# A change to a kernel

A Trainium2 kernel in raw Bass. Each change is traced through the code before it is run; then its result is given, and at the end why.

## The inputs

From the reference program:

~~~python
D_MODEL = 1024
BATCH = 1
SEQ = 512
DEPTH = 2
N_MEM = 256
XA_HEADS = 4
XA_HD = D_MODEL // XA_HEADS
W_A = D_MODEL
H_A = 8
HD_A = W_A // H_A
CONV_A = 4
C_RG = 8.0
W_B = D_MODEL // 2
POOL_WINDOWS = (2, 4, 8, 16)
G_B = len(POOL_WINDOWS)
HD_B = W_B // G_B
IN_AB = 2 * W_A + W_B
OUT_AB = W_A + W_B
CONV_C = 31
D_FF = 3 * D_MODEL
CONV_F = 3
EPS = 1e-6
N_EVEN = (DEPTH + 1) // 2
N_ODD = DEPTH // 2
DEPTH_2 = 1
GRID_W = 64
HEAD_DIM = 64
RWKV_HEADS = 8
RWKV_WIDTH = RWKV_HEADS * HEAD_DIM
DECAY_RANK = 64
ICLR_RANK = 64
GATE_RANK = 128
NA_HEADS = 8
NA_WIDTH = NA_HEADS * HEAD_DIM
NA_MAX_WIN_ROWS = 8
NA_WIN_COLS = 16
N_GROUPS = 4
EXPERTS_PER_GROUP = 8
N_EXPERTS = N_GROUPS * EXPERTS_PER_GROUP
D_EXPERT = 256
TOP_K_IN_GROUP = 2
RMS_EPS = 1e-6
GN_EPS = 64e-5
NEG_INF = -1e30
RWKV_COLS = 3 * RWKV_WIDTH + 2 * DECAY_RANK + 2 * ICLR_RANK + GATE_RANK
NA_COLS = 3 * NA_WIDTH
GATE_COLS = 2 * D_MODEL
IN_COLS = RWKV_COLS + NA_COLS + GATE_COLS
def setup_inputs(seed=0):
    out = dict(first_inputs(seed))
    for name, value in second_inputs(seed + 1).items():
        if name != "x":
            out[name + "_2"] = value
    return out
def setup_inputs(seed=0):
    import zlib
    import numpy as np
    out = dict(_drawn_inputs(seed))
    spreads = {}
    factors = {'a_gate_x_b': 4.694,
     'a_gate_a_b': 8.0,
     'c_b_pw1': 3.386,
     'c_ln_b': 3.149,
     'xa_norm': 4.07,
     'xa_mem_norm': 2.908,
     'lnx_g_2': 2.937,
     'lnx_b_2': 6.447,
     'q_gain_2': 8.0,
     'k_gain_2': 8.0,
     'rpb_2': 7.654,
     'b_gate_2': 8.0,
     'b_router_group_2': 46.943,
     'b_router_expert_2': 3.135}
    for name, (base, spread) in spreads.items():
        noise = np.random.default_rng([zlib.crc32(name.encode()), seed]).standard_normal(out[name].shape)
        drawn = base * np.exp(spread * noise) if base else spread * noise
        out[name] = __import__('jax').numpy.asarray(drawn.astype(out[name].dtype))
    for name, factor in factors.items():
        out[name] = (out[name] * factor).astype(out[name].dtype)
    return out
~~~

## The kernel

This version passes the check below. Parts that the changes do not touch are left out, as marked.

~~~python
import itertools
import math
from contextlib import ExitStack
import numpy as np
import concourse.bass as bass
from concourse import mybir
F32 = mybir.dt.float32
F32R = mybir.dt.float32r
U8 = mybir.dt.uint8
U32 = mybir.dt.uint32
ALU = mybir.AluOpType
ACT = mybir.ActivationFunctionType
AX_X = mybir.AxisListType.X
P = 128
D = 1024
S = 512
# ... lines 17 to 28 left out
HEAD = 64
# ... lines 30 to 39 left out
WIDE, ROWS_AHEAD = 4, 3
LOADS_FIRST = 7
NO_ROW = 1 << 16
LEVELS = 6
QUARTER = 32
C_GROUPS = 5
# ... lines 46 to 64 left out
    at, n = {}, 0
    for key, _, _ in _vector_names():
        at[key] = n
# ... lines 68 to 70 left out
        at[key] = n
        n += taps * width // P
    for key in ("q_gain", "k_gain"):
        at[key] = n
# ... lines 75 to 137 left out
def _conv_taps(w):
    p = np.arange(P)
    rows = np.zeros((P, KT, 4, C_GROUPS), np.float32)
# ... lines 141 to 155 left out
    at, n = {}, 0
    for k, v in arrays.items():
        at[k] = (n, v.shape[1])
# ... lines 159 to 164 left out
    def mark(self, *event):
        self.count += self.step
        assert self.value.get(event, self.count) == self.count, event
        self.value[event] = self.count
        return self.sem, self.step
    def at(self, *event):
        return self.sem, (self.value.get(event, self.step) if Line.counting else self.value[event])
# ... lines 172 to 174 left out
    def matmul(self, *args, **kw):
        return self
# ... lines 177 to 179 left out
    def then_inc(self, *args):
        return self
    def wait_ge(self, *args):
        return self
def build(nc, stream, vectors, consts, rconsts, x_in, mem_in, gates_w, group_w, lora_w,
# ... lines 185 to 193 left out
    def sb(ctx, name, shape, dt=F32):
        one = ctx.enter_context(nc.sbuf_tensor(name, shape, dt))
        over = math.prod(shape[1:]) * (1 if dt == U8 else 4) % 64
        if 0 < over <= 32:
            ctx.enter_context(nc.sbuf_tensor(f"fill{next(fill)}", [P, 8], F32))
# ... lines 199 to 209 left out
    bank = [stack.enter_context(nc.psum_tensor(f"bank{i}", [P, S], F32)) for i in range(8)]
# ... lines 211 to 296 left out
    first_half.close()
    with ExitStack() as ph:
        rc_at, n_rc = _places(_rwkv_consts())
# ... lines 300 to 308 stand in the diff
        na_score = sb(ph, "na_score", [P, 4, S])
        na_pT = sb(ph, "na_pT", [P, 4, S])
        rw_tail = sb(ph, "rw_tail", [P, 2, S])
# ... lines 312 to 314 left out
        for d in range(2):
            of_direction(d, "GA")
        for d in range(2):
            of_direction(d, "X", "LT")
        rw_rkv12 = []
        for part in range(2):
            for i in range(SLOTS):
                place_of = (i - mixers_at) % SLOTS, part
                if place_of in ((0, 1), (1, 0)):
                    rw_rkv12.append(sb(ph, f"rw_rkv{len(rw_rkv12) + 1}", [P, 3, S]))
                    of_direction(len(rw_rkv12) - 1, "U")
                else:
                    for names in {(0, 0): ("XT2",), (1, 1): ("UW",), (2, 0): ("MT2",), (2, 1): ("N", "S")}[place_of]:
# ... lines 328 to 341 stand in the diff
        rw_tokV2 = sb(ph, "rw_tok_V", [P, 2, 4, P])
        rw_up = sb(ph, "rw_lora_w", [P, 3, RW])
        rw_rkv0 = sb(ph, "rw_rkv0", [P, 3, S])
        rw_c = sb(ph, "rw_constants", [P, n_rc])
        rw_masks = sb(ph, "rw_level_masks", [P, 2 * LEVELS, HEAD], U8)
        na_qk = sb(ph, "na_qk", [P, 2, S])
        rw_omka = sb(ph, "rw_omka", [P, 4])
        for d in range(2):
            of_direction(d, "DC")
# ... lines 351 to 358 left out
    with ExitStack() as ph:
# ... lines 360 to 364 left out
        e_h_row = sb(ph, "e_h_row", [P, ROWS_AHEAD, D])
# ... lines 366 to 421 left out
    row_load = [dma_line(f"e_row_load{i}") for i in range(ROWS_AHEAD)]
# ... lines 423 to 426 left out
    def take_bank(T, name, freed_by, *event):
        b = bank_turn[0] % 7
        assert bank_of.get(name, b) == b, name
        bank_turn[0] += 1
        if bank_freed[b]:
            T.wait_ge(*bank_freed[b][0].at(*bank_freed[b][1]))
        bank_freed[b] = (freed_by, event)
        bank_of[name] = b
        return bank[b]
    def held(*name):
        return bank[bank_of[name]]
# ... lines 438 to 453 left out
    def act_split(A, m):
# ... lines 455 to 457 left out
        A.activation(ring(m)["hi"][m % SLOTS][:, :], ring(m)["raw"][m % RAW][:, :], ACT.Copy).then_inc(*w_hi.mark(m))
# ... lines 459 to 468 left out
    def matmul(T, out_ap, lhsT, rhs, first=True, last=True):
        return T.matmul(out_ap, lhsT, rhs, start=first, stop=last, skip_group_check=True)
# ... lines 471 to 474 left out
    def project(T, n, cols, c, acts, tiles, b, done, event, ready=None, width=S, rest=None):
# ... lines 476 to 487 left out
        return V.scalar_tensor_tensor(out=out_ap, in0=in0, scalar=scalar, in1=in1, op0=op0, op1=op1)
    def ts(V, out_ap, a, s1, s2, op0, op1=None):
# ... lines 490 to 498 left out
    def act_norm_tile(A, i, j, x_ready, xg_free=None, square_free=None):
# ... lines 500 to 532 left out
    def pool_norm_sums(G, i, beside=None):
# ... lines 534 to 554 left out
    def pe_norm_sums(T, i):
# ... lines 556 to 560 left out
        matmul(T, bank[7][:, :], const("ones"), square[:, (KT - 1) % 2, :], False, True).then_inc(
# ... lines 562 to 571 left out
    def pe_out(T, units, cols, acts, tiles, done, tag, i=None, ready=None, opened=None, after=None):
# ... lines 573 to 584 left out
    def act_out(A, units, cols, added, tag, i, xg_free, square_free, beside=None, after=None, taken=0):
# ... lines 586 to 597 left out
    def dve_out(V, units, cols, done, added, tag, i=None, bias=None, beside=None, after=None, taken=0):
# ... lines 599 to 615 left out
        if i is not None and i not in (6, 8):
# ... lines 617 to 744 left out
        A.activation(decay_e, decay_s, ACT.Exp, scale=-1.0).then_inc(*act_ab.mark("decay_exp"))
# ... lines 746 to 1056 left out
    def pe_xa_stage(T, l):
# ... lines 1058 to 1064 left out
        def values(u):
# ... lines 1066 to 1068 left out
            for t in range(2):
                b = take_bank(T, (l, "v", u, t), dve_xa, l, "v", u, t)
                rows = slice(t * P, (t + 1) * P)
# ... lines 1072 to 1534 left out
    def pe_second(T, first):
# ... lines 1536 to 1544 left out
        for u in range(2):
# ... lines 1546 to 1548 left out
            for t in range(4):
                rows = slice(t * P, (t + 1) * P)
# ... lines 1551 to 1565 left out
        for m in range(2 * KT):
# ... lines 1567 to 1571 left out
            if m == FIRST_AT:
                T.wait_ge(*rw_const_load.at("up"))
# ... lines 1574 to 1576 left out
    def act_second(A, first):
        A.wait_ge(*x_spilled[0].at("x"))
        for s, (name, u, c, mu) in enumerate(p_shifts):
# ... lines 1580 to 1584 left out
            A.activation(shift_target(s), p_shift[:, s % 2, :], ACT.Copy, scale=p_mu0[:, mu:mu + 1]).then_inc(
# ... lines 1586 to 1619 left out
    def dve_second(V, first):
# ... lines 1621 to 1625 left out
        ts(V, p_gain8[:, :], vcol("q_gain"), HEAD ** -0.5, None, ALU.mult).then_inc(*dve_p.mark("gain8"))
# ... lines 1627 to 1670 left out
        for m in range(2 * KT):
# ... lines 1672 to 1680 left out
            if m == FIRST_AT:
                V.wait_ge(*rw_const_load.at("up"))
                V.tensor_copy(rw_masks[:, :, :].rearrange("p m c -> p (m c)"), rw_masks_f32).then_inc(
# ... lines 1684 to 1714 left out
            yield
    def rconst(name):
        a, n = rc_at[name]
# ... lines 1718 to 1723 stand in the diff
        return ap.unsqueeze(1).to_broadcast([P, n, HEAD])
    def blocks(b, n):
        return b[:, 0:n * HEAD].rearrange("p (n c) -> p n c", c=HEAD)
    def fours(q):
        return slice(4 * q, 4 * q + 4)
    def quad(b):
        return b[:, :].rearrange("p (t c) -> p t c", t=4)
    def by_chunk(ap):
        return ap.rearrange("p (c t) -> p c t", t=CHUNK)
    def even_odd(ap):
        return ap.rearrange("p (i e) j -> p e i j", e=2)
    rw_masks_f32 = x[:, 3:5, :].rearrange("p a b -> p (a b)")[:, 0:2 * LEVELS * HEAD]
# ... lines 1736 to 1743 left out
    def wait_stored(E):
        for i in range(P_GATE + 2 * KT - STAGES, P_GATE + 2 * KT):
            E.wait_ge(*p_store[i % STAGES].at(i))
# ... lines 1747 to 1755 left out
    def sp_before_combine(Y):
        for d in range(2):
            Y.wait_ge(*pe_rw[d].at("UW", 3, 1))
# ... lines 1759 to 1769 left out
    def sp_first(Y):
# ... lines 1771 to 1773 left out
        Y.dma_start(rw_up[:, :, :], lora_w).then_inc(*rw_const_load.mark("up"))
# ... lines 1775 to 1780 left out
    def sp_mixers(Y):
# ... lines 1782 to 1795 left out
        def attention():
# ... lines 1797 to 1800 left out
            for t in range(4):
# ... lines 1802 to 1805 left out
                for half in range(2):
# ... lines 1807 to 1809 left out
                    for a in range(2):
                        for par in range(2):
                            at = 1 - a + 4 * (1 - half)
                            Y.dma_start(na_bias[a * HEAD:(a + 1) * HEAD, par, :, :],
                                        bias_na[2 * t + par, at:at + 10, :, :].rearrange("m q k -> q m k")).then_inc(
# ... lines 1815 to 1831 left out
    def pe_parts(T):
# ... lines 1833 to 1838 left out
        def spread(T, b, columns):
            for i in range(4):
                for e in range(2):
                    mm = matmul(T, b[half_rows(e), i * P:(i + 1) * P],
                                columns[:, 2 * i + e:2 * i + e + 1].to_broadcast([P, HEAD]), const("ident"))
# ... lines 1844 to 1858 left out
            T.wait_ge(*dve_kk.at("inv", t))
            mm = spread(T, b, kk_inv)
            mm.then_inc(*pe_kk.mark("inv", t))
# ... lines 1862 to 1869 stand in the diff
                b = take_bank(T, (name, t, d), by_act, name, t)
                matmul(T, b[:, :], rw_up[half_rows(d), m, t * P:(t + 1) * P], low[half_rows(d), :]).then_inc(
                    *done.mark(name, t))
            yield from steps(PREP_STEPS - 1 - d)
            b = take_bank(T, ("At", t, d), by_act, "At", t, 1)
            T.wait_ge(*by_dve.at("A", t))
# ... lines 1876 to 1881 stand in the diff
                    for q in range(2):
                        for e in range(2):
                            rows, c = half_rows(q ^ e), half_rows(2 * i + e)
                            mm = matmul(T, b[q][half_rows(e ^ cross), i * HEAD:(i + 1) * HEAD], lhs[rows, c],
                                        rhs[rows, c])
                        if i == 3:
                            mm.then_inc(*done.mark(name, t, q))
            def block_product(b, n, e, out_half, lhs, rhs):
                return matmul(T, b[half_rows(out_half), n * HEAD:(n + 1) * HEAD], lhs[half_rows(e), n, :],
# ... lines 1891 to 1900 stand in the diff
            for q in range(2):
                T.wait_ge(*by_dve.at("lak", t, q))
            for par in range(2):
                for i in range(4):
                    for e in range(2):
                        mm = matmul(T, b[half_rows(e), (4 * par + i) * HEAD:(4 * par + i + 1) * HEAD],
                                    one["U"][half_rows(e), block_at(par, e, i), :],
                                    rw_tokV[half_rows(e), i, par * HEAD:(par + 1) * HEAD])
            mm.then_inc(*done.mark("G", t))
# ... lines 1910 to 1916 stand in the diff
                    for e in range(2):
# ... lines 1918 to 1927 stand in the diff
                    T.wait_ge(*pool_rw[d].at(name, t))
                    for i in range(4):
                        mm = T.transpose(b[:, i * P:(i + 1) * P], src[:, i * P:(i + 1) * P], const("ident"))
                    mm.then_inc(*done.mark(name, t))
                T.wait_ge(*by_act.at("U", t, l))
                if l < LEVELS - 1:
                    b_x = take_bank(T, ("X", t, d, l), by_dve, "X", t, l)
                b = take_bank(T, ("XT", t, d, l), by_dve, "XT", t, l)
                for n in range(8):
                    for e in range(2):
                        if l < LEVELS - 1:
                            mx = block_product(b_x, n, e, 1 - e, XT, one["U"])
                        mm = block_product(b, n, e, e, one["U"], XT)
                if l < LEVELS - 1:
                    mx.then_inc(*done.mark("X", t, l))
                mm.then_inc(*done.mark("XT", t, l))
                yield
            T.wait_ge(*by_dve.at("XT", t, LEVELS - 1))
            T.wait_ge(*by_act.at("G", t))
            for par in range(2):
                b = take_bank(T, ("UW", t, d, par), by_act, "UW", t, par)
                for i in range(4):
                    for e in range(2):
                        mm = matmul(T, b[half_rows(e), i * P:(i + 1) * P], XT[half_rows(e), block_at(par, e, i), :],
                                    one["GA"][half_rows(e), par, i, :])
# ... lines 1953 to 1969 stand in the diff
                T.wait_ge(*(act_tail.at("y", t - 1) if t else act_norm.at(7, "root")))
            def y_within(q):
                T.wait_ge(*by_dve.at("Lrk", t, q))
# ... lines 1973 to 1991 stand in the diff
                b = take_bank(T, ("S", t, d, step), by_dve, "S", t, step)
                c = order[step]
                T.wait_ge(*by_dve.at("S", t, step - 1))
                for par in range(2):
                    hc = slice(par * HEAD, (par + 1) * HEAD)
                    mm = matmul(T, b[hc, 0:HEAD], MT[hc, c, :], one["S"][hc, c, :])
                mm.then_inc(*done.mark("S", t, step))
                if step == 1:
                    y_within(1)
            yield
            T.wait_ge(*by_dve.at("S", t, 6))
            for c in range(8):
                for par in range(2):
                    hc = slice(par * HEAD, (par + 1) * HEAD)
                    o = slice(c * CHUNK, (c + 1) * CHUNK)
                    mm = matmul(T, bank[7][hc, o], one["S"][hc, c, :], R[hc, o], False, d == 1 and c == 7)
# ... lines 2008 to 2030 left out
        def attention():
            for u in range(8):
# ... lines 2033 to 2037 left out
                for i in na_order:
                    qt, hc = 2 * half + i % 2, half_rows(i // 2)
                    b = take_bank(T, ("na_s", u, i), dve_na, "score", u, i)
                    matmul(T, b[:, :], na_qk[hc, 0, qt * P:(qt + 1) * P], na_qk[hc, 1, :]).then_inc(
# ... lines 2042 to 2058 left out
                for k in range(4):
                    T.wait_ge(*act_na.at("pT", u, k))
                    for par in range(2):
                        hc = half_rows(par)
# ... lines 2063 to 2066 left out
    def act_parts(A):
        def quarter(t):
            return [key(t)] + [direction(t, d) for d in range(2)]
        def act_identities(t, d):
            one, done = rw[d], act_rw[d]
            A.activation(one["X"][:, :, :], repeated(rconst("ident2"), 8), ACT.Copy).then_inc(*done.mark("X", t))
            if t >= 2:
                A.wait_ge(*pe_rw[d].at("UW", t - 2, 1))
            A.activation(one["XT2"][:, t % 2], repeated(rconst("ident2"), 8), ACT.Copy).then_inc(*done.mark("XT", t))
        def key(t):
# ... lines 2077 to 2086 left out
            A.activation(rw_tokV2[:, t % 2], quad(held("tokV", t)), ACT.Copy).then_inc(*act_kk.mark("tokV", t))
        def direction(t, d):
            done, by_pe, by_dve = act_rw[d], pe_rw[d], dve_rw[d]
            one = rw[d]
# ... lines 2091 to 2093 left out
            dR, dA, dH = (t2, t3, t0) if d == 0 else (t1, t0, t3)
            A.wait_ge(*by_pe.at("lw", t))
            if t:
                A.wait_ge(*pool_rw[d].at("tokB", t - 1))
            A.activation(t0, held("lw", t, d)[:, :], ACT.Sigmoid, bias=vcol(w0, t)).then_inc(*done.mark("lw", t))
            A.wait_ge(*by_pe.at("a", t))
            A.activation(t1, held("a", t, d)[:, :], ACT.Sigmoid, bias=vcol(a0, t)).then_inc(*done.mark("a", t))
            yield from steps(3)
            if t:
                A.wait_ge(*pe_rw[d].at("U", t - 1, LEVELS - 1))
                act_identities(t, d)
            yield
            A.wait_ge(*by_dve.at("cumulative", t))
# ... lines 2107 to 2118 stand in the diff
            yield from steps(PREP_STEPS - 6 - d)
            if t == 0:
                A.wait_ge(*pe_p.at("logit", 2 * KT - 1))
                act_identities(t, d)
            A.wait_ge(*by_pe.at("At", t))
            if t:
                A.wait_ge(*by_pe.at("UW", t - 1, 1))
            for par in range(2):
# ... lines 2127 to 2135 stand in the diff
            A.activation(one["GA"][:, :, :, 0:HEAD], held("G", t, d)[:, :].rearrange("p (a t c) -> p a t c", a=2, t=4),
                         ACT.Copy).then_inc(*done.mark("G", t))
            for l in range(1, LEVELS):
                A.wait_ge(*by_pe.at("U", t, l))
                A.activation(one["U"][:, :, :], blocks(held("U", t, d, l), 8), ACT.Copy).then_inc(*done.mark("U", t, l))
                yield
                if l == 3 or l == 4:
                    name = ("tokB", "tokK")[l - 3]
                    A.wait_ge(*by_pe.at(name, t))
                    if t:
# ... lines 2146 to 2152 stand in the diff
                if t:
                    A.wait_ge(*by_pe.at("y", t - 1))
                A.activation(one["UW"][:, par, :, :], quad(held("UW", t, d, par)), ACT.Copy).then_inc(
                    *done.mark("UW", t, par))
# ... lines 2157 to 2159 left out
        def tail(t):
# ... lines 2161 to 2166 left out
            A.activation(rw_tail[:, 0, :], bank[7][:, :], ACT.Copy).then_inc(*act_tail.mark("y", t))
# ... lines 2168 to 2172 left out
            A.activation(tail_root, held("tail_var", t)[:, 0:8], ACT.Sqrt, scale=1.0 / HEAD,
                         bias=const("gn_eps")).then_inc(*act_tail.mark("root", t))
            if t == 3:
                A.wait_ge(*y_reload[0].at("y"))
                for k in range(3):
                    A.activation(mix_y_hi[:, k, :], y_tile(0, k), ACT.Copy).then_inc(*act_mix.mark("y_hi", 0, k))
            for step in range(TAIL_STEPS - 2):
                yield
        def attention():
            for u in range(8):
# ... lines 2183 to 2194 left out
                for k in range(4):
                    A.wait_ge(*pe_na.at("t", u, k))
                    A.activation(na_pT[:, k, :], held("na_t", u, k)[:, :], ACT.Copy).then_inc(
# ... lines 2198 to 2204 left out
                A.activation(na_out[:, 2 * P * half:2 * P * (half + 1)], held("na_o", u)[:, 0:2 * P], ACT.Copy).then_inc(
# ... lines 2206 to 2211 left out
    def dve_parts(V):
# ... lines 2213 to 2223 left out
            V.tensor_tensor(rw_kk[:, :], rw_kk[:, :], held("kk_inv", t)[:, :], ALU.mult).then_inc(
                *dve_kk.mark("kk", t))
        def direction(t, d):
            done, by_pe, by_act = dve_rw[d], pe_rw[d], act_rw[d]
# ... lines 2228 to 2235 stand in the diff
            up, low = up_low[d]
            yield from steps(2 + d)
            V.wait_ge(*by_act.at("lw", t))
            ts(V, t0, t0, -float(np.exp(-0.5)), None, ALU.mult).then_inc(*done.mark("lw", t))
            V.wait_ge(*done.now())
            V.tensor_tensor_scan(t2, rconst("reset"), t0, 0.0, ALU.mult, ALU.add).then_inc(*done.mark("cumulative", t))
            yield
            V.wait_ge(*by_act.at("a", t))
            if t:
                V.wait_ge(*by_pe.at("tokK", t - 1))
                V.wait_ge(*pool_rw[d].at("tokB", t - 1))
            ts(V, Kh, t1, vcol("k_a", t), rw_omka[:, t:t + 1], ALU.mult, ALU.add).then_inc(*done.mark("kd0", t))
            V.wait_ge(*done.now())
            V.tensor_tensor(Kh, Kh, k_, ALU.mult).then_inc(*done.mark("kd", t))
            V.wait_ge(*done.at("cumulative", t))
            V.tensor_tensor(t3, t2, t0, ALU.subtract).then_inc(*done.mark("before", t))
            yield
            V.wait_ge(*dve_kk.at("kk", t))
            V.tensor_tensor(Bh, kk, t1, ALU.mult).then_inc(*done.mark("kka", t))
# ... lines 2255 to 2264 left out
            V.wait_ge(*by_act.at("R", t))
            V.tensor_tensor(R, R, r_, ALU.mult).then_inc(*done.mark("R", t))
            V.wait_ge(*by_act.at("A", t))
            stt(V, A_, A_, -1.0, kk, ALU.mult, ALU.mult).then_inc(*done.mark("A", t))
            yield
            V.wait_ge(*by_act.at("B", t))
            V.tensor_tensor(K, B, Kh, ALU.mult).then_inc(*done.mark("K", t))
            V.tensor_tensor(B, B, Bh, ALU.mult).then_inc(*done.mark("B", t))
            yield from steps(PREP_STEPS - 6 - d)
            for q in range(2):
                V.wait_ge(*by_pe.at("AB", t, q))
                V.wait_ge(*by_act.at("XT", t))
                V.copy_predicated(one["X"][:, fours(q), :], repeated(rw_masks[:, low, :], 4),
                                  blocks(held("AB", t, d, q), 4)).then_inc(*done.mark("X0", t, q))
# ... lines 2279 to 2303 stand in the diff
                                      blocks(held("X", t, d, l), 8)).then_inc(*done.mark("X", t, l))
                V.wait_ge(*by_pe.at("XT", t, l))
                V.copy_predicated(XT[:, :, :], repeated(rw_masks[:, 2 * l + up, :], 8),
                                  blocks(held("XT", t, d, l), 8)).then_inc(*done.mark("XT", t, l))
                yield
            yield
# ... lines 2310 to 2323 stand in the diff
            V.memset(St[:, order[0], :], 0.0).then_inc(*done.mark("S", t, -1))
            for step in range(7):
                yield
                c, c_next = order[step], order[step + 1]
                V.wait_ge(*by_pe.at("S", t, step))
                if step == 0:
                    V.wait_ge(*done.at("N", t, 1))
                V.tensor_tensor(St[:, c_next, :], held("S", t, d, step)[:, 0:HEAD], N_[:, c, :], ALU.add).then_inc(
                    *done.mark("S", t, step))
            yield
        def tail(t):
# ... lines 2335 to 2342 left out
            stt(V, yt, held("tail_sum", t)[:, :], -1.0 / HEAD, yt, ALU.mult, ALU.add).then_inc(
# ... lines 2344 to 2364 left out
        def attention():
            for u in range(8):
                yield
                for i in na_order:
                    st = na_stat[:, i, 0:4]
                    at = 2 - 2 * (i % 2)
                    rows = na_bias[:, i // 2, at:at + 8, :].rearrange("p m k -> p (m k)")
# ... lines 2372 to 2376 left out
                    V.tensor_tensor(na_score[:, i, :], held("na_s", u, i)[:, :], rows, ALU.add).then_inc(
# ... lines 2378 to 2394 left out
    def pool_parts(G):
        def quarter(t):
            return [direction(t, d) for d in range(2)]
        def pool_decays(t, d):
# ... lines 2399 to 2402 left out
            G.tensor_tensor(one["MT2"][:, t % 2], rconst("ident2").unsqueeze(1).to_broadcast([P, 8, HEAD]),
                            one["DC"][:, :].unsqueeze(2).to_broadcast([P, 8, HEAD]), ALU.mult).then_inc(
                *pool_rw[d].mark("MT", t))
        def direction(t, d):
            done, by_act, by_dve = pool_rw[d], act_rw[d], dve_rw[d]
            one = rw[d]
            Bh, Kh, ksum = one["Bh"][:, :], one["Kh"][:, :], rw_ksum[:, t % 2, :]
            dH = rw_temps[d][0 if d == 0 else 3]
            yield from steps(3 + d)
            G.wait_ge(*by_dve.at("kd", t))
            if t >= 2:
                G.wait_ge(*dve_tail.at("scaled", t - 2))
            if d == 1:
                G.wait_ge(*dve_rw[0].at("kd", t))
                G.tensor_tensor(ksum, rw[0]["Kh"][:, :], Kh, ALU.add).then_inc(*done.mark("ksum", t))
# ... lines 2418 to 2422 left out
            G.wait_ge(*by_act.at("H", t))
            G.wait_ge(*by_dve.at("K", t))
            if d == 0:
                G.wait_ge(*pool_rw[1].at("ksum", t))
            G.tensor_tensor(Kh, Kh, dH, ALU.mult).then_inc(*done.mark("tokK", t))
            G.wait_ge(*by_dve.at("B", t))
            G.tensor_tensor(Bh, Bh, dH, ALU.mult).then_inc(*done.mark("tokB", t))
# ... lines 2430 to 2453 left out
    def pe_combine(T):
# ... lines 2455 to 2469 left out
        for k in range(KT):
            if k == 2:
                T.wait_ge(*act_norm.at(8, "square", KT - 1))
                matmul(T, bank[7][:, :], const("ones"), square[:, (KT - 1) % 2, :], False, True).then_inc(
# ... lines 2474 to 2485 left out
    def act_combine(A):
        for side, name in enumerate(("o_rwkv", "o_na")):
# ... lines 2488 to 2492 left out
            for k in range(0 if side else 3, 4):
                A.activation(mix_y_hi[:, k, :], y_tile(side, k), ACT.Copy).then_inc(*act_mix.mark("y_hi", side, k))
            for half in range(2):
                if (side, half) != (0, 0):
                    act_take(A, place[(name, half)])
                if side:
                    for j in range(4 * half, 4 * half + 4):
                        A.wait_ge(*dve_mix.at("sum", j))
                        A.activation(mix_z_hi[:, j, :], mix_gate[:, j % 4, :], ACT.Copy).then_inc(
# ... lines 2502 to 2599 left out
    def sp_experts(Y):
        Y.wait_ge(*pe_mix.at("mix_x", KT - 1))
        Y.dma_start(e_c[:, :], econsts).then_inc(*e_const_load.mark("constants"))
        Y.dma_start(e_rb[:, :], router_b).then_inc(*e_const_load.mark("bias"))
        Y.wait_ge(*w_lo.at(router_unit))
        for m in range(LOADS_FIRST):
            sp_load_expert(Y, m)
# ... lines 2607 to 2612 stand in the diff
            if e_units[m][0] < N_EXPERTS:
                sp_load_expert(Y, m)
        for k in range(PAIRS + 1):
            if k < PAIRS:
# ... lines 2617 to 2631 left out
    def pe_rows_of_tile(T, j):
        T.wait_ge(*act_e.at("h", j))
        b = take_bank(T, ("rows", j), act_e, "row", j, 3)
        for t in range(4):
            mm = T.transpose(b[:, t * P:(t + 1) * P], h_tile(j)[:, t * P:(t + 1) * P], const("ident"))
        mm.then_inc(*pe_e.mark("rows", j))
    side_rows = [slice(CAP * s, CAP * (s + 1)) for s in range(2)]
    def pe_turn_rows(T, k):
        T.wait_ge(*row_load[k % ROWS_AHEAD].at(k))
# ... lines 2641 to 2720 left out
    def act_h_tile(A, j):
        if j >= 4:
            A.wait_ge(*pe_e.at("rows", j - 2))
# ... lines 2724 to 2726 left out
    def act_rows_of_tile(A, j):
        A.wait_ge(*pe_e.at("rows", j))
# ... lines 2729 to 2732 left out
    def act_turn_rows(A, k):
# ... lines 2734 to 2736 left out
        A.activation(e_h_turned[:, k % 2, 0:4, :], held("turn", k, 0)[:, :].rearrange("p (k c) -> p k c", k=4),
                     ACT.Copy).then_inc(*act_e.mark("h_turned", k, 0))
    def act_experts(A):
# ... lines 2740 to 2746 left out
        A.activation(r_g_tmp, r_g_tmp, ACT.Exp).then_inc(*act_e.mark("g_exp"))
        A.activation(r_w2, r_w2, ACT.Exp).then_inc(*act_e.mark("w2_exp"))
        A.wait_ge(*h_store.at(3))
        act_turn_rows(A, 0)
        for k in range(PAIRS + 1):
# ... lines 2752 to 2759 left out
            if k >= 1:
# ... lines 2761 to 2763 left out
                A.activation(e_y_row[:, (k - 1) % 2, 0:S], held("down", k - 1, 0)[:, :], ACT.Copy).then_inc(
                    *act_e.mark("y", k - 1))
            if k < PAIRS:
                A.wait_ge(*pe_e.at("turn_he", k))
                A.activation(e_he_turned[:, k % 2, :, :],
                             held("turn_he", k)[:, 0:2 * P].rearrange("p (k c) -> p k c", k=2), ACT.Copy).then_inc(
# ... lines 2770 to 2818 left out
        for c, one in enumerate((r_one1, r_one2)):
# ... lines 2820 to 2823 left out
        V.tensor_tensor(r_both.rearrange("p e t -> p t e"), r_choice[0], r_choice[1], ALU.add).then_inc(*dve_e.mark("both"))
# ... lines 2825 to 2839 left out
    def dve_place_rows(V):
# ... lines 2841 to 2844 left out
        ts(V, r_blocks, count, float(CAP + 1), None, ALU.is_ge).then_inc(*dve_e.mark("blocks", 1))
        for m in range(2, S // CAP):
# ... lines 2847 to 2849 left out
            V.wait_ge(*dve_e.at("blocks", m - 1))
# ... lines 2851 to 2854 left out
        V.wait_ge(*dve_e.at("blocks", S // CAP - 1))
# ... lines 2856 to 2876 left out
        V.tensor_tensor(r_quot, r_quot, over_tiles(econst("expert")), ALU.add).then_inc(*dve_e.mark("block_at"))
# ... lines 2878 to 2946 left out
    def pool_gather(G, dst, src, index, limit=None):
# ... lines 2948 to 2950 left out
        return G.indirect_dma_start(dst, None, src, at_rows, bounds_check=limit, oob_is_err=False)
    def pool_load_rows(G, k):
        if k >= ROWS_AHEAD:
            G.wait_ge(*pe_e.at("turn", k - ROWS_AHEAD, 1))
        pool_gather(G, e_h_row[:, k % ROWS_AHEAD, :], h_rows, e_table[:, e_order[k]:e_order[k] + 1], S - 1).then_inc(
            *row_load[k % ROWS_AHEAD].mark(k))
# ... lines 2957 to 2969 left out
            if n < len(e_units) and e_units[n][0] >= N_EXPERTS:
                G.wait_ge(*unit_read(m))
                pool_load_spare(G, n)
# ... lines 2973 to 2982 stand in the diff
                pool_load_spare(G, m)
        if ROWS_AHEAD < PAIRS:
            pool_load_rows(G, ROWS_AHEAD)
        for k in range(PAIRS + 1):
# ... lines 2987 to 2989 left out
            if k + 1 + ROWS_AHEAD < PAIRS:
                pool_load_rows(G, k + 1 + ROWS_AHEAD)
# ... lines 2992 to 3040 left out
    def gpsimd_program(G):
# ... lines 3042 to 3050 left out
        G.wait_ge(*rw_const_load.at("up"))
# ... lines 3052 to 3069 left out
        for one in lines:
# ... lines 3071 to 3082 left out
def _unit_arrays(inp):
# ... lines 3084 to 3097 left out
    for l in range(DEPTH):
        for m in "kvqo":
            w[f"w{m}{l}"] = pack(inp[f"xa_w{m}"][l], 2 * P)
        up = inp["f_w_up"][l]
# ... lines 3102 to 3180 left out
~~~

## The check

Each version is built for the chip and then run in the instruction-level simulator with its race detector on. The run must end, and the outputs must be finite and agree with the reference within bounds. A version can fail by a data race, a semaphore race, a deadlock, NaN or inf, wrong values, a read of memory that it has not written, or a refusal by the build. The simulator fills memory that was never written with NaN and refuses most reads of bytes that still belong to an earlier tile.

## Change 1, to the kernel above

~~~diff
--- before.py
+++ after.py
@@ -300,9 +300,9 @@
         rw = [{}, {}]
         def of_direction(d, *names):
             for m in names:
-                shape = {"R2": [P, 2, S], "MT2": [P, 2, 8, HEAD], "XT2": [P, 2, 8, HEAD], "tokB": [P, 4, P],
+                shape = {"AR": [P, 3, S], "TB": [P, 16, HEAD], "MT2": [P, 2, 8, HEAD], "XT2": [P, 2, 8, HEAD],
                          "tokK": [P, 4, P], "GA": [P, 2, 4, P], "UW": [P, 2, 4, P], "DC": [P, 8]}.get(m, None)
-                if m in ("A", "B", "K", "Bh", "Kh"):
+                if m in ("B", "K", "Bh", "Kh"):
                     shape = [P, S]
                 rw[d][m] = sb(ph, f"rw_{m}{d}", shape or [P, 8, HEAD])
         na_v = sb(ph, "na_v", [P, 2, 4, P])
@@ -328,14 +328,14 @@
                         for d in range(2):
                             of_direction(d, names)
         for d in range(2):
-            of_direction(d, "tokB", "tokK")
+            of_direction(d, "TB", "tokK")
         for d in range(2):
-            of_direction(d, "Lrb", "Lrk")
+            of_direction(d, "Lrk")
         rw_gap = sb(ph, "rw_gap", [P, 264])
         for d in range(2):
-            of_direction(d, "A", "B", "K", "Bh", "Kh")
+            of_direction(d, "B", "K", "Bh", "Kh")
         for d in range(2):
-            of_direction(d, "R2")
+            of_direction(d, "AR")
         rw_key = sb(ph, "rw_key", [P, 2, S])
         rw_kk = sb(ph, "rw_kk", [P, S])
         rw_ksum = sb(ph, "rw_ksum", [P, 2, S])
@@ -1718,6 +1718,20 @@
         return rw_c[:, a:a + n]
     def block_at(par, e, i):
         return 4 * (par ^ e) + i
+    def r_of(d, t):
+        return rw[d]["AR"][:, 2 * (t % 2), :]
+    def a_of(d):
+        return rw[d]["AR"][:, 1, :]
+    def ar_of(d, t):
+        return rw[d]["AR"][:, t % 2:t % 2 + 2, :]
+    def tok_b(d):
+        return rw[d]["TB"][:, 0:8, :].rearrange("p (i a) c -> p i (a c)", a=2)
+    def low_rb(d):
+        return rw[d]["TB"][:, 8:16, :]
+    def two_of(b, rows, i):
+        return b[rows, i * P:(i + 1) * P].rearrange("p (w c) -> p w c", w=2)
+    def part_of(b, w):
+        return b[:, :].rearrange("p (i w c) -> p w i c", w=2, c=HEAD)[:, w]
     def half_rows(e):
         return slice(e * CHUNK, (e + 1) * CHUNK)
     def repeated(ap, n):
@@ -1862,8 +1876,8 @@
         def direction(t, d):
             done, by_act, by_dve = pe_rw[d], act_rw[d], dve_rw[d]
             one, rw_tokV = rw[d], rw_tokV2[:, t % 2]
-            R, MT = one["R2"][:, t % 2, :], one["MT2"][:, t % 2]
-            A_, B, K, Bh, Kh = [one[m][:, :] for m in ("A", "B", "K", "Bh", "Kh")]
+            R, A_, AR, MT = r_of(d, t), a_of(d), ar_of(d, t), one["MT2"][:, t % 2]
+            B, K, Bh, Kh = [one[m][:, :] for m in ("B", "K", "Bh", "Kh")]
             XT = one["XT2"][:, t % 2]
             yield from steps(1 + d)
             for m, (name, low) in enumerate((("lw", wl), ("a", al))):
@@ -1876,6 +1890,15 @@
             for i in range(4):
                 mm = T.transpose(b[:, i * P:(i + 1) * P], A_[:, i * P:(i + 1) * P], const("ident"))
             mm.then_inc(*done.mark("At", t))
+            def pair_products(name, lhs, freed):
+                b = [take_bank(T, (name, t, d, q), by_dve, freed, t, q) for q in range(2)]
+                for i in range(4):
+                    for q in range(2):
+                        for e in range(2):
+                            rows, c = half_rows(q ^ e), half_rows(2 * i + e)
+                            mm = matmul(T, two_of(b[q], half_rows(e), i), lhs[rows, c], AR[rows, :, c])
+                        if i == 3:
+                            mm.then_inc(*done.mark(name, t, q))
             def products(name, lhs, rhs, freed_by, freed, cross=0):
                 b = [take_bank(T, (name, t, d, q), freed_by, freed, t, q) for q in range(2)]
                 for i in range(4):
@@ -1891,10 +1914,10 @@
                               rhs[half_rows(e), n, :])
             T.wait_ge(*by_dve.at("B", t))
             products("AB", A_, B, by_dve, "X0", 1)
-            products("BL", B, A_, by_act, "LT", 1)
-            products("BA", B, A_, by_dve, "XT0")
-            yield
-            products("KA", K, A_, by_dve, "lak")
+            pair_products("BA", B, "Lrb")
+            yield
+            T.wait_ge(*by_dve.at("K", t))
+            pair_products("KA", K, "Lrk")
             yield
             b = take_bank(T, ("G", t, d), by_act, "G", t)
             T.wait_ge(*act_kk.at("tokV", t))
@@ -1910,7 +1933,7 @@
             for l in range(1, LEVELS):
                 b = take_bank(T, ("U", t, d, l), by_act, "U", t, l)
                 if l == 1:
-                    T.wait_ge(*by_act.at("LT", t, 1))
+                    T.wait_ge(*by_act.at("LT", t, 1, 1))
                 else:
                     T.wait_ge(*by_dve.at("XT", t, l - 1))
                 for n in range(8):
@@ -1918,10 +1941,6 @@
                         mm = block_product(b, n, 1 - e, e, one["LT"], one["X"])
                 mm.then_inc(*done.mark("U", t, l))
                 yield
-                if l == 1:
-                    products("BR", B, R, by_dve, "Lrb")
-                if l == 2:
-                    products("KR", K, R, by_dve, "Lrk")
                 if l == 3 or l == 4:
                     name, src = (("tokB", Bh), ("tokK", Kh))[l - 3]
                     b = take_bank(T, (name, t, d), by_act, name, t)
@@ -1953,17 +1972,21 @@
                 mm.then_inc(*done.mark("UW", t, par))
             yield
             T.wait_ge(*by_act.at("UW", t, 1))
-            b_eo = [take_bank(T, ("MN", t, d, e), by_dve, "N", t, e) for e in range(2)]
-            UW, tokB, tokK = one["UW"], one["tokB"], one["tokK"]
+            b_mz = [take_bank(T, ("MZ", t, d, e), by_dve, "Z", t, e) for e in range(2)]
+            b_n = [take_bank(T, ("N", t, d, e), by_dve, "N", t, e) for e in range(2)]
+            UW, TB, tokB, tokK = one["UW"], one["TB"], tok_b(d), one["tokK"]
+            for q in range(2):
+                T.wait_ge(*by_dve.at("Lrb", t, q))
             corners = [(par, e, half_rows(par), half_rows(e)) for par in range(2) for e in range(2)]
             for i in range(4):
-                o, o2 = slice(i * HEAD, (i + 1) * HEAD), slice((4 + i) * HEAD, (5 + i) * HEAD)
+                o = slice(i * HEAD, (i + 1) * HEAD)
                 for par, e, hc, rows in corners:
-                    matmul(T, b_eo[e][hc, o], UW[rows, par, i, HEAD:P], tokB[rows, i, hc])
+                    at, n = 2 * i + par, 8 + block_at(par, e, i)
+                    matmul(T, two_of(b_mz[e], hc, i), UW[rows, par, i, HEAD:P], TB[rows, at:n + 1:n - at, :])
                 for par, e, hc, rows in corners:
-                    matmul(T, b_eo[e][hc, o2], tokB[rows, i, hc], UW[rows, par, i, 0:HEAD], True, False)
+                    matmul(T, b_n[e][hc, o], tokB[rows, i, hc], UW[rows, par, i, 0:HEAD], True, False)
                 for par, e, hc, rows in corners:
-                    mm = matmul(T, b_eo[e][hc, o2], tokK[rows, i, hc], rw_tokV[rows, i, hc], False, True)
+                    mm = matmul(T, b_n[e][hc, o], tokK[rows, i, hc], rw_tokV[rows, i, hc], False, True)
             mm.then_inc(*done.mark("MN", t))
             opened = d == 1
             if not opened:
@@ -1973,19 +1996,11 @@
                 for i in range(4):
                     at = [(q ^ e, half_rows(q ^ e), half_rows(e), half_rows(2 * i + e)) for e in range(2)]
                     for par, hc, rows, o in at:
-                        matmul(T, bank[7][hc, o], UW[rows, par, i, 0:HEAD], one["Lrb"][rows, 4 * q + i, :],
+                        matmul(T, bank[7][hc, o], UW[rows, par, i, 0:HEAD], TB[rows, 8 + 4 * q + i, :],
                                not opened and q == 0 and i == 0, False)
                     for par, hc, rows, o in at:
                         matmul(T, bank[7][hc, o], rw_tokV[rows, i, hc], one["Lrk"][rows, 4 * q + i, :], False, False)
             y_within(0)
-            b_z = [take_bank(T, ("Z", t, d, e), by_dve, "Z", t, e) for e in range(2)]
-            for i in range(4):
-                for q in range(2):
-                    for e in range(2):
-                        par, n = q ^ e, 4 * q + i
-                        mm = matmul(T, b_z[e][half_rows(par), i * HEAD:(i + 1) * HEAD], UW[half_rows(e), par, i, HEAD:P],
-                                    one["Lrb"][half_rows(e), n, :])
-            mm.then_inc(*done.mark("Z", t))
             order = chunk_order[d]
             for step in range(7):
                 yield
@@ -2107,12 +2122,12 @@
             A.wait_ge(*by_dve.at("rest", t))
             if t:
                 A.wait_ge(*pool_rw[d].at("MT", t - 1))
-                A.wait_ge(*by_pe.at("KR", t - 1, 1))
+                A.wait_ge(*by_pe.at("KA", t - 1, 1))
             if t >= 2:
                 A.wait_ge(*by_pe.at("y", t - 2))
             A.activation(one["DC"][:, :], by_chunk(t2)[:, :, CHUNK - 1], ACT.Exp).then_inc(*done.mark("DC", t))
-            A.activation(one["R2"][:, t % 2, :], dR, ACT.Exp).then_inc(*done.mark("R", t))
-            A.activation(one["A"][:, :], dA, ACT.Exp).then_inc(*done.mark("A", t))
+            A.activation(r_of(d, t), dR, ACT.Exp).then_inc(*done.mark("R", t))
+            A.activation(a_of(d), dA, ACT.Exp).then_inc(*done.mark("A", t))
             A.activation(one["B"][:, :], dR, ACT.Exp, scale=-1.0).then_inc(*done.mark("B", t))
             yield
             A.activation(dH, dH, ACT.Exp).then_inc(*done.mark("H", t))
@@ -2127,9 +2142,11 @@
                 A.activation(one["GA"][:, par, :, HEAD:P], quad(held("At", t, d))[:, :, par * HEAD:(par + 1) * HEAD],
                              ACT.Copy).then_inc(*done.mark("At", t, par))
             for q in range(2):
-                A.wait_ge(*by_pe.at("BL", t, q))
-                A.activation(one["LT"][:, fours(q), :], blocks(held("BL", t, d, q), 4), ACT.Copy).then_inc(
-                    *done.mark("LT", t, q))
+                A.wait_ge(*by_pe.at("BA", t, q))
+                for e in range(2):
+                    A.activation(one["LT"][half_rows(1 - e), fours(q), :],
+                                 part_of(held("BA", t, d, q), (t + 1) % 2)[half_rows(e)], ACT.Copy).then_inc(
+                        *done.mark("LT", t, q, e))
             yield
             yield
             A.wait_ge(*by_pe.at("G", t))
@@ -2146,7 +2163,8 @@
                         A.wait_ge(*by_pe.at("MN", t - 1))
                     else:
                         wait_stored(A)
-                    A.activation(one[name][:, :, :], quad(held(name, t, d)), ACT.Copy).then_inc(*done.mark(name, t))
+                    A.activation(tok_b(d) if l == 3 else one["tokK"][:, :, :], quad(held(name, t, d)), ACT.Copy).then_inc(
+                        *done.mark(name, t))
                 yield
             for par in range(2):
                 A.wait_ge(*by_pe.at("UW", t, par))
@@ -2228,8 +2246,8 @@
             one = rw[d]
             r_, k_, v_ = rkv_of(t)
             kk = rw_kk[:, :]
-            R, MT = one["R2"][:, t % 2, :], one["MT2"][:, t % 2]
-            A_, B, K, Bh, Kh = [one[m][:, :] for m in ("A", "B", "K", "Bh", "Kh")]
+            R, A_, MT = r_of(d, t), a_of(d), one["MT2"][:, t % 2]
+            B, K, Bh, Kh = [one[m][:, :] for m in ("B", "K", "Bh", "Kh")]
             N_, St = one["N"], one["S"]
             XT = one["XT2"][:, t % 2]
             t0, t1, t2, t3 = rw_temps[d]
@@ -2279,25 +2297,29 @@
             for q in range(2):
                 V.wait_ge(*by_pe.at("BA", t, q))
                 V.copy_predicated(XT[:, fours(q), :], repeated(rw_masks[:, up, :], 4),
-                                  blocks(held("BA", t, d, q), 4)).then_inc(*done.mark("XT0", t, q))
+                                  part_of(held("BA", t, d, q), (t + 1) % 2)).then_inc(*done.mark("XT0", t, q))
             yield
             for q in range(2):
                 V.wait_ge(*by_pe.at("KA", t, q))
-                V.tensor_tensor(one["U"][:, fours(q), :], blocks(held("KA", t, d, q), 4),
+                V.tensor_tensor(one["U"][:, fours(q), :], part_of(held("KA", t, d, q), (t + 1) % 2),
                                 repeated(rconst(f"strict{up}"), 4), ALU.mult).then_inc(*done.mark("lak", t, q))
-            yield
+            for name, product in (("Lrb", "BA"), ("Lrk", "KA")):
+                if name == "Lrk":
+                    yield
+                    yield
+                elif t == 0:
+                    wait_stored(V)
+                else:
+                    V.wait_ge(*by_pe.at("S", t - 1, 2))
+                if name == "Lrb":
+                    V.wait_ge(*by_act.at("LT", t, 1, 1))
+                for q in range(2):
+                    low_ri = low_rb(d) if name == "Lrb" else one["Lrk"]
+                    V.tensor_tensor(low_ri[:, fours(q), :], part_of(held(product, t, d, q), t % 2),
+                                    repeated(rconst(f"incl{up}"), 4), ALU.mult).then_inc(*done.mark(name, t, q))
             for l in range(1, LEVELS):
-                yield
-                if l == 1 or l == 2:
-                    name, product = (("Lrb", "BR"), ("Lrk", "KR"))[l - 1]
-                    if t == 0:
-                        wait_stored(V)
-                    for q in range(2):
-                        V.wait_ge(*by_pe.at(product, t, q))
-                        if t:
-                            V.wait_ge(*by_pe.at("S", t - 1, 2))
-                        V.tensor_tensor(one[name][:, fours(q), :], blocks(held(product, t, d, q), 4),
-                                        repeated(rconst(f"incl{up}"), 4), ALU.mult).then_inc(*done.mark(name, t, q))
+                if l > 1:
+                    yield
                 if l < LEVELS - 1:
                     V.wait_ge(*by_pe.at("X", t, l))
                     V.copy_predicated(one["X"][:, :, :], repeated(rw_masks[:, 2 * l + low, :], 8),
@@ -2310,14 +2332,12 @@
             V.wait_ge(*by_pe.at("MN", t))
             V.wait_ge(*pool_rw[d].at("MT", t))
             for e in range(2):
-                mn = held("MN", t, d, e)[:, :].rearrange("p (m c j) -> p m c j", m=2, c=4)
-                V.tensor_tensor(even_odd(MT[:, :, :])[:, e], even_odd(MT[:, :, :])[:, e], mn[:, 0], ALU.add).then_inc(
-                    *done.mark("MT", t, e))
-                V.tensor_copy(even_odd(N_[:, :, :])[:, e], mn[:, 1]).then_inc(*done.mark("N", t, e))
-            V.wait_ge(*by_pe.at("Z", t))
+                V.tensor_tensor(even_odd(MT[:, :, :])[:, e], even_odd(MT[:, :, :])[:, e],
+                                part_of(held("MZ", t, d, e), 0), ALU.add).then_inc(*done.mark("MT", t, e))
+                V.tensor_copy(even_odd(N_[:, :, :])[:, e], blocks(held("N", t, d, e), 4)).then_inc(*done.mark("N", t, e))
             for e in range(2):
                 chunks = R.rearrange("p (i e c) -> p e i c", e=2, c=CHUNK)[:, e]
-                V.tensor_tensor(chunks, chunks, blocks(held("Z", t, d, e), 4), ALU.add).then_inc(*done.mark("Z", t, e))
+                V.tensor_tensor(chunks, chunks, part_of(held("MZ", t, d, e), 1), ALU.add).then_inc(*done.mark("Z", t, e))
             order = chunk_order[d]
             if t:
                 V.wait_ge(*by_pe.at("y", t - 1))
@@ -2607,6 +2627,7 @@
         Y.wait_ge(*act_e.at("row", KT - 1, 3))
         for t in range(4):
             Y.dma_start(h_rows[t * P:(t + 1) * P, :], row_of(t, slice(0, D))).then_inc(*h_store.mark(t))
+        Y.wait_ge(*row_load[0].at(0))
         for m in range(LOADS_FIRST, RAWS):
             if m == WIDE + RAW + 2 * (SLOTS - 1):
                 Y.wait_ge(*pe_e.at("router"))
@@ -2973,10 +2994,11 @@
     def pool_experts(G):
         G.wait_ge(*h_store.at(3))
         G.wait_ge(*dve_e.at("table"))
+        for k in range(ROWS_AHEAD - 1):
+            pool_load_rows(G, k)
         G.memset(e_spread[:, 512 + 8 * BLOCKS:D], 0.0).then_inc(*pool_e.mark("cleared"))
         G.wait_ge(*pool_e.at("cleared"))
-        for k in range(ROWS_AHEAD):
-            pool_load_rows(G, k)
+        pool_load_rows(G, ROWS_AHEAD - 1)
         G.wait_ge(*pe_e.at("router"))
         for m in range(RAWS):
             if e_units[m][0] >= N_EXPERTS:
~~~

### Trace

1. Inventory, in diff order.
- `of_direction`: AR [P,3,S] replaces R2 and A. TB [P,16,HEAD] replaces tokB and Lrb.
- Allocation order follows those names.
- Helpers `r_of`, `a_of`, `ar_of`, `tok_b`, `low_rb`, `two_of`, `part_of` are new.
- PE: BL, BR and KR are removed. BA and KA become 128-column `pair_products`, with banks freed by "Lrb" and "Lrk".
- PE: the l==1 wait becomes ("LT", t, 1, 1). MN/Z become banks MZ and N, with one strided TB operand.
- ACT: R and A targets, LT copies in halves from BA, tokB target, and KR wait becomes KA wait.
- DVE: XT0 and lak read through `part_of`. Lrb and Lrk move before the level loop. MT, N and Z read the new banks.
- SP experts: one added wait on row_load[0].
- Pool experts: two row gathers move before the memset.

2. AR layout. For t=0, `r_of` is slot 0 and `ar_of` is slots 0:2, so w=0 is R and w=1 is A. For t=1, `r_of` is slot 2 and `ar_of` is 1:3, so w=0 is A and w=1 is R. t=2 repeats t=0 and t=3 repeats t=1. A is read as `part_of(..., (t + 1) % 2)`, giving 1, 0, 1, 0. R is read as `t % 2`, giving 0, 1, 0, 1. Both agree with the layout.

3. Are R and A complete when AR is streamed? PE has `T.wait_ge(*by_dve.at("A", t))` before At and `T.wait_ge(*by_dve.at("B", t))` before AB. DVE marks R, then A, then K, then B, so B covers R and A. The added wait for "K" covers the KA stationary. Overwriting A at t is guarded by `by_pe.at("KA", t - 1, 1)`, the last read of A of t-1. R at t-2 is guarded by "y", t-2. Closed.

4. Shapes. `AR[rows, :, c]` is 64 partitions × 2 × 64, or 128 output columns. `two_of` gives columns i*128 to i*128+127, so four i fill 512 fp32, one bank. `part_of` splits "(i w c)" and yields [P,4,64], matching `fours(q)`. The operands take their partitions from dim 0 alone.

5. TB slice `at:n + 1:n - at`. At par=0, e=0, i=0 it is 0:9:8, giving blocks 0 and 8. At par=1, e=0, i=2 it is 5:15:9, giving 5 and 14. At par=1, e=1, i=3 it is 7:12:4, giving 7 and 11. Block 2i+par is tokB[rows,i,hc], and 8+block_at is the Lrb block that old Z used, with q=par^e. Values agree. PE waits on Lrb for both q, and on UW, which follows the tokB copy in ACT's queue. The N bank opens with start=True on (hc,o), then accumulates tokK in those columns before another start reaches that bank half. No partial sum is lost.

6. TB reuse. Lrb(t) overwrites blocks 8:16 after S(t-1,2). S(t-1,2) follows `y_within(1)` in step 1, and PE matmuls complete in program order. The tokB copy waits for MN(t-1), which also contains Z. Closed.

7. LT in halves: `half_rows(1 - e)` is written from BA `half_rows(e)`. Old BL used cross=1, with output in half e^1. The same value lands in the same place. The last mark is (t,1,1), and PE waits for it. The BA bank has two readers, ACT for LT and DVE for XT0 and Lrb. Lrb waits for LT(t,1,1), so freeing on Lrb covers both. However, XT0 waits only for `by_pe.at("BA", t, q)`, and ACT's LT copy also waits only for that. Two engines may read one bank × quadrant together. The Trainium skill's PSUM page says a ScalarE read with a VectorE read there raises a collision. This is a possible B fault, depending on whether such a read pair is reported.

8. Bank lifetimes, since BA is now held longer. `take_bank` rotates through 7 banks, and each take waits for the event recorded by the take 7 before. Are d=0 and d=1 in the same round? PE yields (1+d)+(PREP_STEPS-1-d) = PREP_STEPS for either d, so the heavy step falls in the same generator round. The driver is left out; the compensating -d points to ordinary round-robin.

9. Takes of that round, numbered from 0. d=0: At 0, AB 1 and 2, BA 3 and 4. There is no yield among these. d=1: At 5, AB 6 and 7, BA 8 and 9. Then each direction yields, and the next round starts with KA of d=0 at 10 and 11. Take 10 uses bank 3, whose holder is BA(t,0,q=0), recorded as freed by DVE ("Lrb", t, 0). Take 11 uses bank 4, freed by ("Lrb", t, 1).

10. Can DVE reach Lrb(t,0) first? Its d=0 order is X0, XT0, yield, then `V.wait_ge(*by_pe.at("KA", t, q))` for both q with lak, and only then Lrb. KA is marked at i==3 in `pair_products`, which takes both banks before its first matmul. PE waits on Lrb(t,0), while DVE, in order, waits on KA(t,0) before Lrb. This is a cycle.

11. Would extra takes by attention, key, tail or quarter t-1 break it? They come between take 4 and KA and only make bank 3 come round sooner. Whichever PE instruction then takes bank 3 waits for Lrb(t,0), while KA(t,0) stands behind it on PE. So extra takes do not help. If d=1 were stepped first, the roles swap: five d=0 takes fall between BA(t,1) and KA(t,1), with the same result. Only a driver that separates the two directions by a round escapes, since then only KA's own takes would follow BA at once.

12. Did the earlier version have this cycle? There BA was freed by "XT0", which precedes the lak wait, and BL was freed by ACT's LT, which needs no KA. Lrb and Lrk freed BR and KR, which were taken only at l=1 and l=2. The removed early release creates the cycle at t=0.

13. KA is freed by Lrk, which comes two yields after Lrb on DVE and has no new PE wait of its own. G and U takes may wait on it, but Lrk precedes the X(l=1) wait in the direction's DVE order. The U(1) take does not close another cycle within a direction.

14. MZ is freed by Z(e) and N by N(e). DVE issues MT(0), N(0), MT(1), N(1), Z(0), Z(1). The S takes later wait for those, and DVE needs only MN and the pool's MT for them. Closed.

15. Experts. Gathers k=0 and k=1 run after h_store and the table, before clearing e_spread. Gather destinations are e_h_row slots 0 and 1, and the memset targets e_spread. Pool waits `pool_e.at("cleared")` before gather 2 as before. SP's wait on row_load[0] needs h_store, issued just above it, and the table. Whether the table depends on later SP loads is in left-out lines. No fault shown.

16. Weighing. The cycle of steps 9 to 11 is met in the first quarter and is certain under a round-robin driver. The ACT/DVE read pair of step 7 is only possible, and comes beside it. Values and shapes close. The forecast is a deadlock: PE taking a KA bank waits for Lrb while DVE waits for KA. The main doubt is the unseen driver.

Verdict before the run: it deadlocks (chance of passing: 27 in 100).

### Result

The version failed with a data race.

~~~text
PsumBankConflict: PSUM bank conflict (core 0): DVE READ(bank1) and the earlier Activation READ(bank1) both use PSUM bank 1, partitions 0-31, and nothing orders them: the earlier instruction is Activation instruction #692 and engine DVE is only synchronized with Activation instructions through #689.
Prior Instruction I-16894 : ACT Activation wait:S[pe_rwkv0]>=6 out=[dt.float32@rw_LT0_set+32768:[[512, 64], [1, 256]]] in=[dt.float32@bank1_set+64:[[512, 64], [128, 4], [1, 64]], 0, 1, 0] func=ActivationFunctionType.Copy  update:S[act_rwkv0]++1
Current Instruction I-20580 : DVE CopyPredicated wait:S[pe_rwkv0]>=6 out=[dt.float32@rw_XT20_set:[[1024, 128], [1, 256]]] in=[dt.uint8@rw_level_masks_set+64:[[768, 128], [0, 4], [1, 64]], dt.float32@bank1_set+64:[[512, 128], [128, 4], [1, 64]]]  update:S[dve_rwkv0]++1
~~~

## Trying a fix

Step 7 found it: DVE's XT0 and Activation #692, copying LT, read BA's bank1 unordered; DVE knows Activation through #689 only. XT0 must wait for both LT halves. Steps 9 to 11 found a likely second fault: Lrb must precede the KA wait, and Lrk follow lak.

~~~diff
--- before.py
+++ after.py
@@ -2297,15 +2297,14 @@
             for q in range(2):
                 V.wait_ge(*by_pe.at("BA", t, q))
+                V.wait_ge(*by_act.at("LT", t, q, 1))
                 V.copy_predicated(XT[:, fours(q), :], repeated(rw_masks[:, up, :], 4),
                                   part_of(held("BA", t, d, q), (t + 1) % 2)).then_inc(*done.mark("XT0", t, q))
             yield
-            for q in range(2):
-                V.wait_ge(*by_pe.at("KA", t, q))
-                V.tensor_tensor(one["U"][:, fours(q), :], part_of(held("KA", t, d, q), (t + 1) % 2),
-                                repeated(rconst(f"strict{up}"), 4), ALU.mult).then_inc(*done.mark("lak", t, q))
             for name, product in (("Lrb", "BA"), ("Lrk", "KA")):
                 if name == "Lrk":
-                    yield
-                    yield
+                    for q in range(2):
+                        V.wait_ge(*by_pe.at("KA", t, q))
+                        V.tensor_tensor(one["U"][:, fours(q), :], part_of(held("KA", t, d, q), (t + 1) % 2),
+                                        repeated(rconst(f"strict{up}"), 4), ALU.mult).then_inc(*done.mark("lak", t, q))
                 elif t == 0:
                     wait_stored(V)
@@ -2318,4 +2317,6 @@
                     V.tensor_tensor(low_ri[:, fours(q), :], part_of(held(product, t, d, q), t % 2),
                                     repeated(rconst(f"incl{up}"), 4), ALU.mult).then_inc(*done.mark(name, t, q))
+            yield
+            yield
             for l in range(1, LEVELS):
                 if l > 1:
~~~

Each XT0 read now follows both LT reads of its bank, and Lrb frees the BA banks without needing KA. Lrk frees KA directly after lak, while the yields before the levels keep their number. The main risk is the wait for S(t-1,2): if the left-out driver puts that product behind KA(t) on PE, a deadlock remains for t above 0. Other left-out bank users also leave doubt. Chance of passing: 64 in 100.

The patched version deadlocked.

~~~text
DeadlockException: Deadlock detected!
simulate(): machine quiescent with 35 timeline(s) still parked — deadlock:
  core 0 I-10075: parked on DeviceAcquire { device: Engine { engine: PE, component: WAIT_STAGE }, role: OTHER, parts: DeviceParts { mask: 65535, mode: 0 } }
  core 0 I-10075: parked on SemWait { wait: SyncWait { sync_type: semaphore, id: 167, ant_name: Some("dve_rwkv0"), wait_mode: sem_ge_imm, wait_value: Some(56), wait_reg: None }, receive_overhead_ns: 29 }
  core 0 I-10076: parked on DeviceAcquire { device: Engine { engine: PE, component: WAIT_STAGE }, role: OTHER, parts: DeviceParts { mask: 65535, mode: 0 } }
  core 0 I-10077: parked on DeviceAcquire { device: Engine { engine: PE, component: WAIT_STAGE }, role: OTHER, parts: DeviceParts { mask: 65535, mode: 0 } }
[cut]
~~~

### A second try, on top of the first

The first fault is gone; the first patch fell short, as Lrb still came too late. The message is cut: PE I-10075 waits for dve_rwkv0 at 56. With one hidden mark, "rest", likely in direction 0, Lrb(1,0) is mark 44 + 16 = 60 if quarter 0 is finished; with S(0,3) to S(0,6) still to come it is 56. Ten takes stand at one round: At 0, AB 1 and 2, BA 3 and 4, then direction 1's five. Take 10, likely one issued ahead of S(0,2) of direction 0 on PE, gets BA's bank and waits for Lrb(1,0), which waits for S(0,2). Lrb must run beside XT0 without that wait. PE likely issues `y_within(1)`, the last reader, before BA(1), so the BA wait covers it.

~~~diff
--- before.py
+++ after.py
@@ -2300,7 +2300,7 @@
                 V.copy_predicated(XT[:, fours(q), :], repeated(rw_masks[:, up, :], 4),
                                   part_of(held("BA", t, d, q), (t + 1) % 2)).then_inc(*done.mark("XT0", t, q))
-            yield
             for name, product in (("Lrb", "BA"), ("Lrk", "KA")):
                 if name == "Lrk":
+                    yield
                     for q in range(2):
                         V.wait_ge(*by_pe.at("KA", t, q))
@@ -2309,6 +2309,4 @@
                 elif t == 0:
                     wait_stored(V)
-                else:
-                    V.wait_ge(*by_pe.at("S", t - 1, 2))
                 if name == "Lrb":
                     V.wait_ge(*by_act.at("LT", t, 1, 1))
~~~

Lrb now frees the BA banks in the round that fills them, so PE can go on to S(0,2). Lrb and Lrk follow the old readers through the waits for BA and KA, because PE completes in program order. If the left-out driver puts `y_within(1)` behind BA of the next quarter, a race shows instead. Other left-out takes could still close a cycle, but the recounted value 56 supports this order. Chance of passing: 72 in 100.

The patched version passed the check.

The pass confirms that both faults are cured, though no run tested a hunk alone and none was on a chip. The count 56 and the round guess at left-out lines. ACT and DVE no longer read one BA bank at the same time, but XT0 of one bank may still run beside LT of the other. Lrb has no wait of its own for `y_within(1)`: its reuse of TB is ordered only because PE issues that reader before BA of the next quarter, which left-out lines decide and the passing race check bears out. A mark there, with a wait for it in front of Lrb, would state that order.

## Why change 1 failed

The deciding rule is on the Trainium skill's PSUM page: a ScalarE read and a VectorE read of one bank × quadrant at once collide, and the readers mostly get wrong data. A run on a chip could return wrong data whenever the two overlap. Before the change, LT read BL and XT0 read BA, in separate banks.

The second fault follows from `take_bank`: the event that frees a bank may not depend on PE work queued behind the next take of it.

The trace in hindsight. Step 7 found the pair but made it depend "on whether such a read pair is reported". The page it cited counts reads against reads, and no semaphore orders the two instructions. Step 16 then ranked it below the deadlock as "only possible". That was the wrong step: DVE issues XT0 before `V.wait_ge(*by_pe.at("KA", t, q))`, and ACT's LT copy needs only BA of that pair, so both reads come ahead of the supposed cycle.

The cycle of steps 9 to 11 was never reported. The first try took away its KA wait before it could show, and the deadlock that followed is best explained by another one, through S(t-1,2).

Step 6 wrote "Closed" after checking the reuse of TB for data alone, and step 14 followed the S takes only to the MZ and N banks. Neither asked whether a take issued ahead of an S product of the old quarter could land on a BA bank of the new one, held until Lrb, which itself waited for S(t-1,2). If the count of 56 is right, DVE's add for S(0,2) also stood ahead of Lrb(1,0) in its queue, so the patch needed the moved yield as well as the dropped wait.

To carry over. When two PSUM products are merged into one bank, list each engine that now reads or writes that bank and see that every two accesses by different engines to one quadrant of it are ordered, reads against reads included. Then take the event that frees the bank, follow everything it waits for, with what stands before it in its own queue, and check that none of it stands behind the next take of that bank, also where two quarters overlap.
